# Two-layer transformer trunk with compressed, selected, windowed, sliding and latent attention

A Trainium2 kernel in Tile, and a series of changes to it. Each change is traced through the code, then its result is given.

For each of two layers, `first` and `second` project the normalised input, held transposed in `hT` as fp16 high and low parts, into queries, keys, values and latents with three-term matmuls. Attention runs as a list of `Unit` objects: `score` puts softmax numerators in an arena ring, `turn` transposes them on TensorE or by a DMA from a staging tile, and `values` accumulates into an "O" PSUM tile. `run` and `last_phase` lag the three steps behind each other and fill the gaps with projection, gate or weight work. All on-chip tiles come from one SBUF and one PSUM pool whose tags have fixed slot counts, and tracked reads and writes of each tile produce the semaphore waits. `last_phase` mixes the heads with the gate, multiplies by the output weights, adds the residual and, in the first layer, normalises the input of the next.

## The inputs

The reference program's inputs, by name, type and shape:

~~~text
x: float32 [1, 1024, 1024]
w_in: float32 [2, 1024, 2732]
w_out: float32 [2, 1024, 1024]
norm_pre: float32 [2, 1024]
norm_post: float32 [2, 1024]
cmp_pos: float32 [2, 2, 32, 64]
cmp_w1: float32 [2, 2, 2048, 128]
cmp_w2: float32 [2, 2, 128, 64]
mla_q_norm: float32 [2, 256]
mla_w_uq: float32 [2, 256, 384]
mla_kv_norm: float32 [2, 128]
mla_w_ukv: float32 [2, 128, 512]
swa_sinks: float32 [2, 8]
rel_bias: float32 [12, 32]
~~~

## The kernel

This version passes the check below.

~~~python
import math
from contextlib import ExitStack
import numpy as np
import concourse.bass as bass
import concourse.tile as tile
from concourse import mybir
from concourse._compat import with_exitstack
from concourse.masks import make_identity
F16 = mybir.dt.float16
F32 = mybir.dt.float32
AF = mybir.ActivationFunctionType
OP = mybir.AluOpType
T = 1024
D = 1024
DEPTH = 2
NT = T // 128
KT = D // 128
EPS = 1e-6
SW = 256.0
SQ = 16.0
SP = 256.0
SM = 16.0
SEVAC = SQ / SW
ALPHA = 0.125 / (SQ * SQ)
ALPHA_B = 96.0 ** -0.5 / (SQ * SQ)
OSCALE = 1.0 / (SP * SQ)
NC_CMP = T // 16 - 1
MASKED = -1e30 / ALPHA
L_A = 1151
L_W = 255
L_C = 383
L_M = 126
O_A = 0
O_W = O_A + L_A
O_C = O_W + L_W
O_M = O_C + L_C
L_ALL = O_M + 16 * L_M
def t5_bucket(dist):
    dist = np.maximum(dist, 0)
    large = 16 + (np.log(np.maximum(dist, 1).astype(np.float32) / np.float32(16))
                  / np.float32(math.log(512 / 16)) * np.float32(16)).astype(np.int32)
    return np.where(dist < 16, dist, np.minimum(large, 31))
def bucket_rows():
    d_a = 1023 - np.arange(L_A)
    d_w = 639 - np.arange(L_W)
    d_c = 255 - np.arange(L_C)
    b, m = np.meshgrid(np.arange(16), np.arange(L_M), indexing="ij")
    d_m = (16 * (63 - m) + b - 31).reshape(-1)
    rows = np.zeros((33, L_ALL), np.float32)
    col = 0
    for d, ok in ((d_a, d_a >= 0), (d_w, d_w < 512), (d_c, (d_c >= 0) & (d_c < 128)), (d_m, d_m >= 0)):
        r = np.where(ok, t5_bucket(d), 32)
        rows[r, col + np.arange(d.size)] = 1.0
        col += d.size
    return rows
def rope_rows():
    half = 16
    inv = np.float32(10000.0) ** (-np.arange(half, dtype=np.float32) / np.float32(half))
    ang = (np.arange(T, dtype=np.float32)[:, None] * inv[None, :]).astype(np.float32)
    c = np.cos(ang.astype(np.float64)).astype(np.float32).T * np.float32(SEVAC)
    s = np.sin(ang.astype(np.float64)).astype(np.float32).T * np.float32(SEVAC)
    r = np.stack([np.tile(np.concatenate([c, c]), (4, 1)), np.tile(np.concatenate([-s, s]), (4, 1))], axis=1)
    return r.reshape(128, 2, 2, 512).transpose(2, 0, 1, 3)
def causal_strip():
    p = np.arange(128)[:, None]
    c = np.arange(128)[None, :]
    return np.where(p - c >= 0, 0.0, -1e30 / ALPHA_B).astype(np.float32)
def row_mask():
    return (np.arange(128) >= 31).astype(np.float32).reshape(128, 1)
@with_exitstack
def trunk(ctx, tc, a, out):
    nc = tc.nc
    pool = ctx.enter_context(tc.tile_pool(name="sb", bufs=1))
    psum = ctx.enter_context(tc.tile_pool(name="ps", bufs=1, space=bass.MemoryType.PSUM))
    uid = [0]
    def sb(shape, dtype, tag, bufs=1):
        uid[0] += 1
        return pool.tile(shape, dtype, tag=tag, name=f"{tag}_{uid[0]}", bufs=bufs)
    def view(base, off, shape, dtype):
        size = math.prod(shape[1:])
        v = base[:shape[0], off:off + (size if dtype == F32 else size // 2)]
        if dtype != F32:
            v = v.bitcast(dtype)
        if len(shape) > 2:
            names = "abcd"[:len(shape) - 1]
            v = v.rearrange(f"p ({' '.join(names)}) -> p {' '.join(names)}", **dict(zip(names, shape[1:])))
        return v
    BUFS = {"S": 3, "T": 2, "O": 1, "J": 2}
    def ps(tag):
        uid[0] += 1
        return psum.tile([128, 512], F32, tag=tag, name=f"ps{tag}_{uid[0]}", bufs=BUFS[tag])
    def split(src, scale, hi, lo):
        nc.scalar.activation(hi, src, AF.Copy, scale=scale)
        nc.vector.scalar_tensor_tensor(lo, src, scale, hi, op0=OP.mult, op1=OP.subtract)
    def dma(o, i):
        nc.sync.dma_start(o, i)
    class Ring:
        def __init__(self, base, off, size, slot=1):
            self.base, self.off, self.size, self.slot, self.at, self.live = base, off, size, slot, 0, []
        def take(self, shape, dtype):
            n = math.prod(shape[1:])
            n = n if dtype == F32 else n // 2
            if self.at + n > self.size:
                self.at = 0
            assert all(b <= self.at or a >= self.at + n for a, b in self.live)
            self.live.append((self.at, self.at + n))
            at = self.off + self.at
            self.at += -(-n // self.slot) * self.slot
            return view(self.base, at, shape, dtype)
        def done(self):
            self.live.pop(0)
    arena = sb([128, 7168], F32, "arena")
    HL = ((0, 0), (0, 1), (1, 0))
    ident = sb([128, 128], F32, "ident")
    make_identity(nc, ident)
    half_neg = sb([128, 8], F32, "halfneg")
    nc.vector.memset(half_neg, -0.5)
    cstrip = sb([128, 128], F32, "cstrip")
    rmask = sb([128, 1], F32, "rmask")
    zero = sb([128, 1], F32, "zero")
    nc.vector.memset(zero, 0.0)
    rows_d = nc.dram_tensor("bias_rows", (12, L_ALL), F32, kind="Internal").ap()
    rep_a = nc.dram_tensor("bias_rows_a", (4, 128, O_C), F32, kind="Internal").ap()
    rep_c = nc.dram_tensor("bias_rows_c", (8, 128, L_C), F32, kind="Internal").ap()
    z_d = nc.dram_tensor("gate_rows", (T, D), F32, kind="Internal").ap()
    x1_d = nc.dram_tensor("x_mid", (T, D), F32, kind="Internal").ap()
    def turn_by_dma(o, i):
        nc.sync.dma_start_transpose(o, i)
    def rstd_of(dst, ss, scale, n):
        nc.vector.tensor_scalar(dst, ss, scale, EPS, op0=OP.mult, op1=OP.add)
        nc.gpsimd.tensor_tensor(dst, dst, half_neg[:, :n], op=OP.pow)
    def row_bc(src, l, n):
        return bass.AP(tensor=src.tensor, offset=src.offset + l * n, ap=[[0, 128], [1, n]])
    def rows_ap(h, off, ap):
        return bass.AP(tensor=rows_d.tensor, offset=rows_d.offset + h * L_ALL + off, ap=ap)
    def strip_ap(r, h, off, n):
        pitch = r.shape[2]
        return bass.AP(tensor=r.tensor, offset=r.offset + h * 128 * pitch + off + 127, ap=[[pitch - 1, 128], [1, n]])
    plan = []
    for l in range(DEPTH):
        plan += [(l, g, h) for g in (10, 0, 12, 13, 1, 11, 4, 5, 3, 2, 6, 7, 8, 9, 20, 21, 22, 23) for h in range(2)]
    loaded = {}
    pending = list(plan)
    SIZE = {10: 8 * 204, 11: 1536}
    def load_next():
        if not pending:
            return
        l, g, h = pending.pop(0)
        n = SIZE.get(g, 2048) // 2
        ws = sb([128, T], F32, "ringS", 3)
        if g < 10:
            src = a["w_in"][l, g]
        elif g == 10:
            src = a["w_v"][l]
        elif g == 11:
            src = a["w_up"][l]
        elif g < 20:
            src = a["cmp_w1"][l, g - 12]
        else:
            src = a["w_out"][l, :, (g - 20) * 2048:(g - 19) * 2048]
        dma(ws[:, :n], src[:, h * n:(h + 1) * n])
        loaded[l, g, h] = ws
    def split_half(l, g, h, hi, lo):
        n = SIZE.get(g, 2048) // 2
        ws = loaded.pop((l, g, h))
        split(ws[:, :n], SW, hi[:, h * n:(h + 1) * n], lo[:, h * n:(h + 1) * n])
    def split_into(l, g, hi, lo):
        for h in range(2):
            split_half(l, g, h, hi, lo)
            load_next()
    def bias_setup():
        relT = sb([33, 12], F32, "relT")
        nc.vector.memset(relT[32:33, :], MASKED)
        dma(relT[:32, :], a["relT"])
        nc.vector.tensor_scalar(relT[:32, :], relT[:32, :], 1.0 / ALPHA, None, op0=OP.mult)
        for c0 in range(0, L_ALL, 1024):
            n = min(1024, L_ALL - c0)
            oh = arena[:33, 2048 + c0 % 2048:2048 + c0 % 2048 + T]
            dma(oh[:, :n], a["buckets"][:, c0:c0 + n])
            rw = arena[:12, 4096 + c0 % 2048:4096 + c0 % 2048 + T]
            for s in range(0, n, 512):
                m = min(512, n - s)
                p = ps("S")
                nc.tensor.matmul(p[:12, :m], relT, oh[:, s:s + m], start=True, stop=True)
                nc.scalar.activation(rw[:, s:s + m], p[:12, :m], AF.Copy)
            dma(rows_d[:, c0:c0 + n], rw[:, :n])
        for h in range(4):
            dma(rep_a[h], rows_ap(h, 0, [[0, 128], [1, O_C]]))
        for h in range(8):
            dma(rep_c[h], rows_ap(4 + h, O_C, [[0, 128], [1, L_C]]))
    def normed(hT, xt, xn, gpre, t, hl=None):
        ss = sb([128, 1], F32, "ss", 3)
        nc.scalar.activation(xn, xt, AF.Square, accum_out=ss)
        rs = sb([128, 1], F32, "rs", 3)
        rstd_of(rs, ss, 1.0 / D, 1)
        nc.vector.scalar_tensor_tensor(xn, xt, rs, gpre, op0=OP.mult, op1=OP.mult)
        if hl is not None:
            split(xn, 1.0, hl[:, 0], hl[:, 1])
            for i in range(2):
                turn_by_dma(hT[:, i, :, t * 128:(t + 1) * 128], hl[:, i])
            return
        for h in range(2):
            p = ps("T")
            for k in range(4):
                c = (4 * h + k) * 128
                nc.tensor.transpose(p[:, k * 128:(k + 1) * 128], xn[:, c:c + 128], ident)
            split(p.rearrange("p (k t) -> p k t", k=4), 1.0, hT[:, 0, 4 * h:4 * h + 4, t * 128:(t + 1) * 128],
                  hT[:, 1, 4 * h:4 * h + 4, t * 128:(t + 1) * 128])
    def first_norm(hT):
        r = sb([128, 4128], F32, "R16")
        gpre = view(arena, 0, [128, D], F32)
        for t in range(NT):
            xt = view(r, 1024 * (t % 4), [128, D], F32)
            dma(xt, a["x"][t * 128:(t + 1) * 128, :])
            if t == 0:
                dma(gpre, row_bc(a["norm_pre"], 0, D))
            if t in (1, 2, 3):
                load_next()
            normed(hT, xt, sb([128, D], F32, ("x", "tmp")[t % 2]), gpre, t)
    class Layer:
        pass
    def project(L, wh, sub, c, p):
        w = wh.rearrange("p s (k c) -> p s k c", k=KT)
        for k in range(KT):
            for i, (x, y) in enumerate(HL):
                nc.tensor.matmul(p, w[:, x, k, sub * 128:(sub + 1) * 128], L.hT[:, y, k, c * 512:(c + 1) * 512],
                                 start=(k == 0 and i == 0), stop=(k == KT - 1 and i == 2))
    def by_token(L, wh, width, t, p):
        w = wh.rearrange("p s (k c) -> p s k c", k=KT)
        for k in range(KT):
            for i, (x, y) in enumerate(((0, 0), (1, 0), (0, 1))):
                nc.tensor.matmul(p, L.hT[:, y, k, t * 128:(t + 1) * 128], w[:, x, k, :width],
                                 start=(k == 0 and i == 0), stop=(k == KT - 1 and i == 2))
    def split_w(l, g, base=None):
        n = SIZE.get(g, 2048)
        wh = view(sb([128, 2048], F32, "W", 2) if base is None else base, 0, [128, 2, n], F16)
        split_into(l, g, wh[:, 0], wh[:, 1])
        return wh
    def parts_of(L, p, scale=SEVAC):
        L.ntmp += 1
        t = view(L.sz, 512 * (L.ntmp % 2), [128, 2, 512], F16)
        split(p, scale, t[:, 0], t[:, 1])
        return t
    def all_parts(L, p, c):
        if c == 0:
            L.npair += 1
            L.pair = view(L.sz if L.npair % 2 else sb([128, D], F32, "x"), 0, [128, 2, T], F16)
        cs = slice(c * 512, (c + 1) * 512)
        split(p, SEVAC, L.pair[:, 0, cs], L.pair[:, 1, cs])
        return L.pair if c else None
    def stack(L, p, dst, h, c):
        t = all_parts(L, p, c)
        if t is not None:
            dma(dst[0:64, h], t[:64, 0])
            dma(dst[64:128, h], t[:64, 1])
            dma(dst[64:128, h + 1], t[64:, 0])
            dma(dst[0:64, h + 1], t[64:, 1])
    def rope_table(c):
        t = view(sb([128, D], F32, "x"), 0, [128, 2, 512], F32)
        dma(t, a["rope"][c])
        return t
    def turned(u, us, v, vs, table):
        t = view(sb([128, D], F32, "tmp"), 0, [128, 2, 512], F32)[us]
        nc.vector.tensor_tensor(t[:, 0], u[us], table[us, 0], op=OP.mult)
        nc.vector.tensor_tensor(t[:, 1], v[vs], table[vs, 1], op=OP.mult)
        nc.vector.tensor_tensor(t[:, 0], t[:, 0], t[:, 1], op=OP.add)
        return t[:, 0]
    def latent_tile(L, p, n, xn):
        ss = sb([128, 1], F32, "ss", 3)
        nc.scalar.activation(xn, p, AF.Square, scale=1.0 / SW, accum_out=ss)
        rs = sb([128, 1], F32, "rs", 3)
        rstd_of(rs, ss, 1.0 / n, 1)
        nc.vector.tensor_scalar(xn, p, rs, 1.0 / SW, op0=OP.mult, op1=OP.mult)
    def gained(ps_, g, hi, lo):
        nc.scalar.activation(hi, ps_, AF.Copy, scale=g)
        nc.vector.scalar_tensor_tensor(lo, ps_, g, hi, op0=OP.mult, op1=OP.subtract)
    def compress(L, l, w0):
        xs = [view(L.r, 1040 * s, [128, 2, 16, 65], F16) for s in range(2)]
        pe = sb([128, 2, 16], F32, "pe")
        dma(pe, a["cmp_pos"][l])
        for s in range(2):
            split(pe[:, s], SQ, xs[s][:, 0, :, 64], xs[s][:, 1, :, 64])
        for c in range(2):
            p = ps("J")
            project(L, w0, 1, c, p)
            for s in range(2):
                v = p[64 * s:64 * s + 64].rearrange("p (c j o) -> p o j c", j=8, o=2)
                for o in range(2):
                    dst = xs[s][64 * o:64 * o + 64, :, :8, 32 * c:32 * c + 32]
                    split(v[:, o], SEVAC, dst[:, 0], dst[:, 1])
        return xs
    def compress_hidden(L, l, xs):
        hid = L.hid = sb([128, 2, 64], F32, "hid")
        nc.vector.memset(hid, 0.0)
        hb = sb([128, 2], F32, "hb")
        w2 = L.w2 = sb([128, 192], F32, "w2")
        dma(w2, a["cmp_w2"][l])
        for s in range(2):
            nc.vector.tensor_copy(xs[s][:, :, 8:, 0:64], xs[s][:, :, :8, 1:65])
            w1 = split_w(l, 12 + s, arena[:, 2048 * (s + 1):2048 * (s + 2)])
            p = ps("J")
            for j in range(16):
                for i, (x, y) in enumerate(HL):
                    nc.tensor.matmul(p[:, :65], w1[:, x, j * 128:(j + 1) * 128], xs[s][:, y, j, :],
                                     start=(j == 0 and i == 0), stop=(j == 15 and i == 2))
            nc.vector.tensor_scalar(hb[:, s:s + 1], p[:, 64:65], 1.0 / (SW * SQ), None, op0=OP.mult)
            nc.scalar.activation(hid[:, s, :NC_CMP], p[:, :NC_CMP], AF.Silu, bias=hb[:, s:s + 1], scale=1.0 / (SW * SQ))
    def compressed(L):
        hid, w2 = L.hid, L.w2
        L.KM = sb([128, 2, 64], F16, "KM")
        L.VM = sb([128, 2, 2, 64], F16, "VM")
        nc.vector.memset(L.VM, 0.0)
        p = ps("T")
        nc.tensor.matmul(p[:, :64], w2[:, :128], hid[:, 0], start=True, stop=True)
        split(p[:, :64], SQ, L.KM[:, 0], L.KM[:, 1])
        for half in range(2):
            nc.tensor.matmul(p[64 * half:64 * half + 64, 128:192], hid[:, 1], w2[:, 128:], start=True, stop=True)
        for half in range(2):
            r = slice(64 * half, 64 * half + 64)
            split(p[r, 128:192], SQ, L.VM[r, half, 0], L.VM[r, half, 1])
    def first(L, l, wv):
        L.ntmp = L.npair = 0
        L.sz = sb([128, D], F32, "sz", 2)
        r = L.r = sb([128, 4128], F32, "R16")
        L.ckv = view(r, 0, [128, 2, T], F16)
        L.nrm = view(r, 1024, [128, 2, 2, 512], F16)
        L.up = view(r, 2080, [128, 2, 1536], F16)
        L.xn = [view(r, 3616 + 256 * i, [128, 256], F32) for i in range(2)]
        L.V = sb([128, 2, NT, 192], F16, "V")
        L.G = sb([128, NT, 12], F32, "G")
        for t in range(NT):
            p = ps("J")
            by_token(L, wv, 204, t, p[:, :204])
            split(p[:, :192], SEVAC, L.V[:, 0, t], L.V[:, 1, t])
            nc.vector.tensor_copy(L.G[:, t], p[:, 192:204])
        w0 = split_w(l, 0)
        xs = compress(L, l, w0)
        L.KA = sb([128, 2, 2, T], F16, "KA")
        for c in range(2):
            cs = slice(c * 512, (c + 1) * 512)
            p = ps("J")
            project(L, w0, 0, c, p)
            t = all_parts(L, p, c)
        for w in range(2):
            for half in range(2):
                dma(L.KA[half * 64:half * 64 + 64, w], t[w * 64:w * 64 + 64])
        compress_hidden(L, l, xs)
        nc.scalar.activation(L.G, L.G, AF.Sigmoid, scale=1.0 / SW)
        for h in range(4):
            nc.vector.tensor_mul(L.G[:, 0, 3 * h:3 * h + 1], L.G[:, 0, 3 * h:3 * h + 1], rmask)
        L.stC = view(arena, 0, [128, 8, 256], F32)
        for h in range(8):
            dma(L.stC[:, h], strip_ap(rep_c, h, 0, 256))
        L.nsink = sb([128, 8], F32, "nsink")
        dma(L.nsink, row_bc(a["sinks"], l, 8))
        nc.vector.tensor_scalar(L.nsink, L.nsink, -1.0, None, op0=OP.mult)
        L.gcols = sb([128, 3], F32, "gcols")
        dma(L.gcols, a["lat_norm"][l])
        L.w1 = split_w(l, 1)
        L.KC = sb([128, 2, T], F16, "KC")
        L.KB = sb([96, 4, 2, T], F16, "KB")
        for c in range(2):
            cs = slice(c * 512, (c + 1) * 512)
            table = rope_table(c)
            p = ps("J")
            project(L, L.w1, 0, c, p)
            split(p[:64], SEVAC, L.KC[:64, 0, cs], L.KC[:64, 1, cs])
            v = turned(p, slice(64, 96), p, slice(96, 128), table)
            split(v, 1.0, L.KB[64:96, 0, 0, cs], L.KB[64:96, 0, 1, cs])
        dma(L.KC[64:], L.KC[:64])
        for h in range(1, 4):
            dma(L.KB[64:96, h], L.KB[64:96, 0])
        split_into(l, 11, L.up[:, 0], L.up[:, 1])
        w4 = split_w(l, 4)
        L.QC = sb([128, 8, T], F16, "QC")
        for s in range(2):
            for c in range(2):
                p = ps("J")
                project(L, w4, s, c, p)
                stack(L, p, L.QC, 2 * s, c)
            if s == 0:
                compressed(L)
    def second(L, l):
        up = L.up
        w1 = L.w1.rearrange("p s (k c) -> p s k c", k=KT)[:, :, :, 128:]
        held = {}
        def latent_turn(t):
            if t % 4 == 0:
                held["pt"] = ps("T")
            pt = held["pt"]
            nc.tensor.transpose(pt[:, t % 4 * 128:(t % 4 + 1) * 128], L.xn[t % 2][:, :128], ident)
            if t % 4 == 3:
                cs = slice(t // 4 * 512, (t // 4 + 1) * 512)
                gained(pt, L.gcols[:, 2:3], L.ckv[:, 0, cs], L.ckv[:, 1, cs])
        for t in range(NT):
            p = ps("J")
            tok = slice(t * 128, (t + 1) * 128)
            for k in range(KT):
                for i, (x, y) in enumerate(((0, 0), (1, 0), (0, 1))):
                    nc.tensor.matmul(p[:, :128], L.hT[:, y, k, tok], w1[:, x, k],
                                     start=(k == 0 and i == 0), stop=(k == KT - 1 and i == 2))
            latent_tile(L, p[:, :128], 128, L.xn[t % 2][:, :128])
            if t:
                latent_turn(t - 1)
            yield 1.4
        w5 = split_w(l, 5)
        for s in range(2):
            for c in range(2):
                p = ps("J")
                project(L, w5, s, c, p)
                stack(L, p, L.QC, 4 + 2 * s, c)
                if s == 0 and c == 0:
                    latent_turn(NT - 1)
                yield 5.2
        for i in range(2):
            for c in range(2):
                cs = slice(c * 512, (c + 1) * 512)
                p = ps("J")
                for k, (x, y) in enumerate(HL):
                    nc.tensor.matmul(p, up[:, x, 1024 + i * 128:1024 + (i + 1) * 128], L.ckv[:, y, cs],
                                     start=(k == 0), stop=(k == 2))
                t = all_parts(L, p, c)
                yield 0.7
            for w in range(2):
                dma(L.KB[:64, 2 * i + w], t[w * 64:w * 64 + 64])
        L.VB = sb([128, 2, NT, 256], F16, "VB")
        for t in range(NT):
            p = ps("J")
            for k, (x, y) in enumerate(HL):
                nc.tensor.matmul(p[:, :256], L.ckv[:, y, t * 128:(t + 1) * 128], up[:, x, 1280:1536],
                                 start=(k == 0), stop=(k == 2))
            split(p[:, :256], SEVAC, L.VB[:, 0, t], L.VB[:, 1, t])
            yield 0.4
        w3 = split_w(l, 3)
        L.QB = sb([96, 4, 2, T], F16, "QB")
        nrm = L.nrm
        def query_turn(t):
            pt = ps("T")
            ts = slice(t % 4 * 128, (t % 4 + 1) * 128)
            for k in range(2):
                nc.tensor.transpose(pt[:, k * 128:(k + 1) * 128], L.xn[t % 2][:, k * 128:(k + 1) * 128], ident)
            for k in range(2):
                gained(pt[:, k * 128:(k + 1) * 128], L.gcols[:, k:k + 1], nrm[:, 0, k, ts], nrm[:, 1, k, ts])
        def group(g):
            p = ps("J")
            for k in range(2):
                for i, (x, y) in enumerate(HL):
                    nc.tensor.matmul(p, up[:, x, k * 512 + g * 128:k * 512 + (g + 1) * 128], nrm[:, y, k],
                                     start=(k == 0 and i == 0), stop=(k == 1 and i == 2))
            return p
        def queries(c):
            cs = slice(c * 512, (c + 1) * 512)
            for g in range(2):
                t = parts_of(L, group(g))
                for w in range(2):
                    dma(L.QB[:64, 2 * g + w, :, cs], t[w * 64:w * 64 + 64])
                yield 1.3
            table = rope_table(c)
            t = parts_of(L, turned(group(2), slice(0, 128), group(3), slice(0, 128), table), 1.0)
            for h in range(4):
                dma(L.QB[64:96, h, :, cs], t[32 * h:32 * h + 32])
            yield 2.6
        for t in range(NT):
            p = ps("J")
            by_token(L, w3, 256, t, p[:, :256])
            latent_tile(L, p[:, :256], 256, L.xn[t % 2])
            if t:
                query_turn(t - 1)
            yield 2.8
            if t == 4:
                yield from queries(0)
        w2 = split_w(l, 2)
        L.QA = sb([128, 4, T], F16, "QA")
        for s in range(2):
            for c in range(2):
                p = ps("J")
                project(L, w2, s, c, p)
                stack(L, p, L.QA, 2 * s, c)
                if s == 0 and c == 0:
                    query_turn(NT - 1)
                yield 5.2
                if s == 0 and c == 1:
                    yield from queries(1)
    def gate_path(L, l):
        zs = sb([128, D], F32, "sz", 2)
        w = split_w(l, 6)
        for g in range(6, 10):
            nxt = split_w(l, g + 1) if g < 9 else None
            for t in range(NT if g < 9 else 2):
                gate_columns(L, w, g, t, zs)
                yield 2.6
            w, L.wz = nxt, w
        L.zs = zs
    def gate_columns(L, w, g, t, zs):
        q = t // 2
        zt = view(zs, q % 2 * 512, [128, 2, 256], F32)
        p = ps("J")
        by_token(L, w, 256, t, p[:, :256])
        nc.scalar.activation(zt[:, t % 2], p[:, :256], AF.Copy, scale=1.0 / SW)
        if t % 2:
            dma(z_d[q * 256:(q + 1) * 256, (g - 6) * 256:(g - 5) * 256].rearrange("(t p) c -> p t c", p=128), zt)
    def ttr(o, i0, i1, alpha, init, acc):
        nc.vector.tensor_tensor_reduce(o, i0, i1, -alpha, init, OP.add, OP.min, acc)
    def expo(b, mx, sm):
        nc.scalar.activation(b, b, AF.Exp, bias=mx, scale=-1.0, accum_out=sm)
    BIGF = 3.0e38
    def own(q, h, n, qt):
        return q[:, h:h + n, qt * 128:(qt + 1) * 128].bitcast(F32)
    class Unit:
        def __init__(self, L, kind, qt, h, group, last, rings):
            self.rings = rings
            self.by_dma = len(rings) > 2 and qt >= BY_DMA[kind]
            self.L, self.kind, self.qt, self.h, self.group, self.last = L, kind, qt, h, group, last
            nk = 128 * (qt + 1)
            self.weight = {"slc": nk, "win": min(nk, 640), "cmp": 200, "swa": min(2 * nk, 512), "mla": nk}[kind] + 200
        def score(u):
            L, qt, kind, g = u.L, u.qt, u.kind, u.group
            if "mx" not in g:
                g["mx"] = sb([128, 8], F32, "mx", 4)
                g["sm"] = sb([128, 6], F32, "sm", 4)
            mx, sm = g["mx"], g["sm"]
            qs = slice(qt * 128, (qt + 1) * 128)
            u.pv = []
            if kind == "cmp":
                if "cm" not in g["tile"]:
                    cm = g["tile"]["cm"] = view(L.r, 3072 + 256 * (qt % 2), [128, 4, 64], F32)
                    for i in range(8):
                        dma(cm[i * 16:(i + 1) * 16, :, :NC_CMP],
                            rows_ap(0, O_M + 63 - 8 * qt - i, [[L_M, 16], [L_ALL, 4], [1, NC_CMP]]))
                cm = g["tile"]["cm"]
                b = u.b = u.rings[0].take([128, 128], F32)
                p = ps("S")
                for j in range(2):
                    h = u.h + j
                    r = slice(j * 64, j * 64 + 64)
                    for s in range(2):
                        nc.tensor.matmul(p[:, r], L.QA[:, h, qs], L.KM[:, s], start=(s == 0), stop=(s == 1))
                    ttr(b[:, r], p[:, r], cm[:, h], ALPHA, BIGF, mx[:, 3 * j:3 * j + 1])
                    expo(b[:, r], mx[:, 3 * j:3 * j + 1], sm[:, 3 * j:3 * j + 1])
                    u.pv.append((0, 3 * j, L.VM[:, j]))
                return
            if kind == "swa":
                k0 = max(0, qt - 1)
                nk = 128 * (qt + 1 - k0)
                p = ps("S")
                b = u.b = u.rings[0].take([128, 2 * nk], F32)
                for j in range(2):
                    h = u.h + j
                    col = h % 4
                    r = slice(j * nk, j * nk + nk)
                    for s in range(2):
                        nc.tensor.matmul(p[:, r], L.QC[:, h, qs], L.KC[:, s, k0 * 128:k0 * 128 + nk],
                                         start=(s == 0), stop=(s == 1))
                    ttr(b[:, r], p[:, r], L.stC[:, h, 256 - nk:], ALPHA, L.nsink[:, h:h + 1], mx[:, col:col + 1])
                    expo(b[:, r], mx[:, col:col + 1], sm[:, col:col + 1])
                    for i in range(nk // 128):
                        u.pv.append((len(u.pv), col, L.V[:, :, k0 + i, 128:192]))
                return
            h = u.h
            runs = [(max(0, qt - 3), qt + 1)]
            if qt > 3:
                runs.append((0 if kind != "win" else qt - 4, qt - 3))
            if kind == "mla":
                alpha, col, mid = ALPHA_B, h, 4 + h
                pairs = [(L.QB[:, h, x, qs], L.KB[:, h, y]) for x, y in HL]
            else:
                w = 0 if kind == "slc" else 1
                alpha, col, mid = ALPHA, 3 * (h % 2) + 1 + w, 6 + h % 2
                pairs = [(L.QA[:, h, qs], L.KA[:, w, s]) for s in range(2)]
            todo = []
            c = 0
            b = u.b = u.rings[0].take([128, sum(128 * (k1 - k0) for k0, k1 in runs)], F32)
            for k0, k1 in runs:
                n = 128 * (k1 - k0)
                p = ps("S")
                for i, (q, k) in enumerate(pairs):
                    nc.tensor.matmul(p[:, :n], q, k[:, k0 * 128:k1 * 128], start=(i == 0), stop=(i == len(pairs) - 1))
                if kind == "mla":
                    f = n if k1 <= qt else n - 128
                    cut = [(0, f, zero.to_broadcast([128, f]))] * (f > 0)
                    cut += [(f, 128, cstrip)] * (f < n)
                elif k1 > qt:
                    cut = [(0, n, L.stA[:, h, 768 - n:])]
                elif kind == "win":
                    cut = [(0, 128, L.stA[:, h, :128])]
                else:
                    f = n - 128
                    cut = [(0, f, L.stA[:, h, 128:129].to_broadcast([128, f]))] * (f > 0)
                    cut += [(f, 128, L.stA[:, h, 128:256])]
                for o, m, strip in cut:
                    todo.append((c + o, m, p[:, o:o + m], strip))
                for k in range(k0, k1):
                    v = L.VB[:, :, k, h * 64:(h + 1) * 64] if kind == "mla" else L.V[:, :, k, w * 64:(w + 1) * 64]
                    u.pv.append((len(u.pv), col, v))
                c += n
            init = BIGF
            for i, (o, m, src, strip) in enumerate(todo):
                acc = mx[:, col:col + 1] if i == len(todo) - 1 else mx[:, mid:mid + 1]
                ttr(b[:, o:o + m], src, strip, alpha, init, acc)
                init = acc
            expo(b[:, :c], mx[:, col:col + 1], sm[:, col:col + 1])
        def turn(u):
            n = u.b.shape[1] // 128
            u.pt = u.rings[1].take([128, 2, n, 128], F16)
            if u.by_dma:
                hl = view(u.rings[2](u), 0, [128, 2, 128 * n], F16)
                split(u.b, SP, hl[:, 0], hl[:, 1])
                turn_by_dma(u.pt.rearrange("p s k q -> p (s k) q"), hl.rearrange("p s k -> p (s k)"))
                u.rings[0].done()
                return
            for g in range(0, n, 4):
                m = min(4, n - g)
                p = ps("T")
                for i in range(m):
                    nc.tensor.transpose(p[:, i * 128:(i + 1) * 128], u.b[:, (g + i) * 128:(g + i + 1) * 128], ident)
                split(p[:, :m * 128].rearrange("p (k t) -> p k t", k=m), SP, u.pt[:, 0, g:g + m], u.pt[:, 1, g:g + m])
            u.rings[0].done()
        def values(u):
            g = u.group
            if "O" not in g:
                g["O"] = ps("O")
            last = {key: n for n, (_, key, _) in enumerate(u.pv)}
            seen = set()
            for n, (i, key, v) in enumerate(u.pv):
                for j, (x, y) in enumerate(HL):
                    nc.tensor.matmul(g["O"][:, key * 64:(key + 1) * 64], u.pt[:, x, i, :], v[:, y],
                                     start=(key not in seen and j == 0), stop=(last[key] == n and j == 2))
                seen.add(key)
            u.rings[1].done()
            if u.last:
                getattr(u, "end_" + u.last)()
        def end_swa(u):
            L, g = u.L, u.group
            h0 = u.h // 4 * 4
            sm, mx = g["sm"][:, :4], g["mx"][:, :4]
            e = sb([128, 4], F32, "es", 2)
            nc.vector.tensor_sub(e, mx, L.nsink[:, h0:h0 + 4])
            nc.scalar.activation(e, e, AF.Exp)
            nc.vector.tensor_add(sm, sm, e)
            rc = sb([128, 6], F32, "rc", 3)
            nc.vector.reciprocal(rc[:, :4], sm)
            nc.vector.tensor_scalar(rc[:, :4], rc[:, :4], OSCALE, None, op0=OP.mult)
            nc.vector.tensor_tensor(own(L.QC, h0, 4, u.qt), g["O"][:, :256].rearrange("p (k d) -> p k d", d=64),
                                    rc[:, :4].unsqueeze(2).to_broadcast([128, 4, 64]), op=OP.mult)
        def end_win(u):
            L, g = u.L, u.group
            h0 = u.h // 2 * 2
            rc = sb([128, 6], F32, "rc", 3)
            nc.vector.reciprocal(rc, g["sm"])
            nc.vector.scalar_tensor_tensor(rc, rc, OSCALE, L.G[:, u.qt, 3 * h0:3 * h0 + 6], op0=OP.mult, op1=OP.mult)
            t = sb([128, D], F32, "tmp")[:, :384]
            tv = t.rearrange("p (h b d) -> p h b d", h=2, b=3)
            nc.vector.tensor_tensor(t.rearrange("p (k d) -> p k d", d=64),
                                    g["O"][:, :384].rearrange("p (k d) -> p k d", d=64),
                                    rc.unsqueeze(2).to_broadcast([128, 6, 64]), op=OP.mult)
            nc.gpsimd.tensor_tensor(tv[:, :, 0], tv[:, :, 0], tv[:, :, 1], op=OP.add)
            for j in range(2):
                nc.gpsimd.tensor_tensor(own(L.QA, h0 + j, 1, u.qt), tv[:, j:j + 1, 0], tv[:, j:j + 1, 2], op=OP.add)
        def end_mla(u):
            L, g, qt = u.L, u.group, u.qt
            sz = g["sz"]
            rc = sb([128, 6], F32, "rc", 3)
            nc.vector.reciprocal(rc[:, :4], g["sm"][:, :4])
            nc.vector.tensor_scalar(rc[:, :4], rc[:, :4], OSCALE, None, op0=OP.mult)
            for h in range(4):
                s = sz[:, 256 + h * 64:256 + (h + 1) * 64]
                nc.vector.scalar_tensor_tensor(s, g["O"][:, h * 64:(h + 1) * 64], rc[:, h:h + 1], s,
                                               op0=OP.mult, op1=OP.mult)
    BY_DMA = {"cmp": NT, "slc": 3, "win": 3, "swa": 1, "mla": 0}
    def run(units, filler, total, lag_t, lag_v):
        whole = sum(u.weight for u in units) or 1
        done = spent = 0.0
        more = True
        n = len(units)
        for i in range(n + lag_v):
            if i < n:
                units[i].score()
                done += units[i].weight
            if 0 <= i - lag_t < n:
                units[i - lag_t].turn()
            if 0 <= i - lag_v < n:
                units[i - lag_v].values()
            while more and spent < total * done / whole:
                w = next(filler, None)
                more = w is not None
                spent += w or 0
        for _ in filler:
            pass
    def swa_units(L):
        r = []
        part = sb([128, D], F32, "sz", 2)
        def hl(u):
            return part[:, 256 * (u.h % 4):256 * (u.h % 4) + 512]
        rings = Ring(arena, 2048, 2560), Ring(arena, 4608, 2560), hl
        for hg in (0, 4):
            for qt in range(NT):
                g = {}
                r.append(Unit(L, "swa", qt, hg, g, None, rings))
                r.append(Unit(L, "swa", qt, hg + 2, g, "swa", rings))
        return r
    def nsa_units(L):
        r = []
        parts = {"slc": [sb([128, D], F32, "sz", 2), sb([128, D], F32, "stage_slc")],
                 "win": [sb([128, D], F32, "KC"), sb([128, 640], F32, "stage_win")]}
        def hl(u):
            return parts[u.kind][u.h % 2]
        rings = Ring(arena, 0, 3584), Ring(arena, 3584, 3584), hl
        for qt in range(NT):
            tile = {}
            for h in (0, 2):
                g = {"tile": tile}
                r.append(Unit(L, "cmp", qt, h, g, None, rings))
                for j in range(2):
                    r.append(Unit(L, "slc", qt, h + j, g, None, rings))
                    r.append(Unit(L, "win", qt, h + j, g, "win" if j else None, rings))
        return r
    def third(L, l):
        L.r = sb([128, 4128], F32, "R16")
        L.stA = view(L.r, 0, [128, 4, 768], F32)
        for i in range(2):
            nc.vector.memset(view(L.r, 3072 + 256 * i, [128, 4, 64], F32)[:, :, 63:], MASKED)
        for h in range(4):
            dma(L.stA[:, h, :128], strip_ap(rep_a, h, O_W, 128))
            dma(L.stA[:, h, 128:], strip_ap(rep_a, h, O_A + 384, 640))
    AHEAD = 2
    ZDONE = NT - 3
    def last_phase(L, l, x_src, x_dst):
        mts = [view(arena, 1024, [128, 2, KT, 128], F16), sb([128, 2, KT, 128], F16, "V")]
        hT = None
        if l + 1 < DEPTH:
            gpre = view(arena, 0, [128, D], F32)
            dma(gpre, row_bc(a["norm_pre"], l + 1, D))
        r = sb([128, 4128], F32, "R16")
        wo = [view(r, 2048 * i, [128, 2, 2, D], F16) for i in range(2)]
        gpost = sb([128, D], F32, "KC")
        dma(gpost, row_bc(a["norm_post"], l, D))
        def weights():
            halves = [(l, 20 + i, h) for i in range(4) for h in range(2)] + [(l + 1, 10, h) for h in range(2)]
            for n, (li, g, h) in enumerate(halves):
                if li == l:
                    if n == 2 * len(wo):
                        wo.append(view(sb([128, 2048], F32, "W", 2), 0, [128, 2, 2, D], F16))
                    w = wo[g - 20].rearrange("p s k c -> p s (k c)")
                elif li < DEPTH:
                    if h == 0:
                        nxt["wv"] = view(sb([128, 2048], F32, "KA"), 0, [128, 2, SIZE[10]], F16)
                    w = nxt["wv"]
                if li < DEPTH:
                    split_half(li, g, h, w[:, 0], w[:, 1])
                if n in (5, 8):
                    nxt["hl", n == 8] = view(sb([128, T], F32, "ringS", 3), 0, [128, 2, D], F16)
                else:
                    load_next()
                yield
        nxt = {}
        rings = Ring(arena, 2048, 3072, T), Ring(arena, 5120, 2048, T)
        turn_at, values_at = 1, 2
        if l + 1 == DEPTH:
            turn_at, values_at = 1, 4
            rings = rings[0], Ring(arena, 5120, 2048)
        tiles = [{} for _ in range(NT)]
        units = []
        def room(qt):
            if l + 1 < DEPTH or qt < 2:
                return rings
            if "room" not in nxt:
                spare = sb([128, 8192], F32, "HT")
                def hl(u):
                    return spare[:, 4096 + 2048 * (u.h % 2):]
                nxt["room"] = Ring(spare, 0, 4096, T), hl
            return (rings[0],) + nxt["room"]
        n = 4 * NT
        def gate(qt):
            sz = tiles[qt]["sz"] = sb([128, D], F32, "sz", 2)
            dma(sz, z_d[qt * 128:(qt + 1) * 128, :])
            nc.scalar.activation(sz, sz, AF.Silu)
            for c, q, h in ((0, L.QA, 4), (512, L.QC, 8)):
                s = sz[:, c:c + 64 * h].rearrange("p (k d) -> p k d", d=64)
                nc.gpsimd.tensor_tensor(s, s, own(q, 0, h, qt), op=OP.mult)
        def mixed(qt):
            g = tiles[qt]
            hl = nxt["hl", 0]
            split(g["sz"], SM, hl[:, 0], hl[:, 1])
            g["mt"] = mts[qt % 2]
            turn_by_dma(g["mt"].rearrange("p s k q -> p (s k) q"), hl.rearrange("p s k -> p (s k)"))
        def product(qt, q):
            g = tiles[qt]
            h = q // 2
            cs = slice(h * 512, (h + 1) * 512)
            if q == 0:
                g["y"] = sb([128, D], F32, "tmp")
                g["ss"] = sb([128, 2], F32, "ssy", 3)
                g["x"] = sb([128, D], F32, "x")
                dma(g["x"], x_src[qt * 128:(qt + 1) * 128, :])
            if q % 2 == 0:
                g["p"] = ps("J")
            p = g["p"]
            for k in range(4 * (q % 2), 4 * (q % 2) + 4):
                for i, (x, w) in enumerate(HL):
                    nc.tensor.matmul(p, g["mt"][:, x, k], wo[k // 2][:, w, k % 2, cs],
                                     start=(k == 0 and i == 0), stop=(k == KT - 1 and i == 2))
            if q % 2:
                y = g["y"][:, cs]
                nc.vector.tensor_tensor(y, p, gpost[:, cs], op=OP.mult)
                nc.scalar.activation(p, p, AF.Square, scale=D ** -0.5, accum_out=g["ss"][:, h:h + 1])
        def outcome(qt):
            g = tiles[qt]
            xt, y, ss = g["x"], g["y"], g["ss"]
            rs = sb([128, 1], F32, "rs", 3)
            nc.vector.tensor_scalar(rs, ss[:, 0:1], ss[:, 1:2], EPS * (SM * SW) ** 2, op0=OP.add, op1=OP.add)
            nc.gpsimd.tensor_tensor(rs, rs, half_neg[:, :1], op=OP.pow)
            nc.vector.scalar_tensor_tensor(xt, y, rs, xt, op0=OP.mult, op1=OP.add)
            dma(x_dst[qt * 128:(qt + 1) * 128, :], xt)
            if hT is not None:
                normed(hT, xt, y, gpre, qt, nxt["hl", 1])
        prep = weights()
        gate(0)
        for i in range(n + values_at + AHEAD + 5):
            if i < n:
                if i % 4 == 0:
                    qt = i // 4
                    units += [Unit(L, "mla", qt, h, tiles[qt], "mla" if h == 3 else None, room(qt)) for h in range(4)]
                units[i].score()
            if 0 <= i - turn_at < n:
                units[i - turn_at].turn()
            if 0 <= i - values_at < n:
                units[i - values_at].values()
            if i + 2 < NT:
                gate_columns(L, L.wz, 9, i + 2, L.zs)
            if i == ZDONE and l + 1 < DEPTH:
                hT = sb([128, 2, KT, T], F16, "HT")
            if i % 4 == 2 and i // 4 + 1 < NT:
                gate(i // 4 + 1)
            next(prep, None)
            if i in (0, 6):
                next(prep, None)
            t, j = divmod(i - values_at - 3, 4)
            if j == 0 and 0 <= t < NT:
                mixed(t)
            t, j = divmod(i - values_at - 3 - AHEAD, 4)
            if 0 <= t < NT:
                product(t, j)
            if j == 0 and 0 < t <= NT:
                outcome(t - 1)
        for _ in range(2):
            load_next()
        return hT, nxt.get("wv")
    hT = sb([128, 2, KT, T], F16, "HT")
    first_norm(hT)
    dma(cstrip, a["causal"])
    dma(rmask, a["row_mask"])
    bias_setup()
    wv = view(sb([128, 2048], F32, "KA"), 0, [128, 2, SIZE[10]], F16)
    split_into(0, 10, wv[:, 0], wv[:, 1])
    for l in range(DEPTH):
        L = Layer()
        L.hT = hT
        first(L, l, wv)
        run(swa_units(L), second(L, l), 80.0, 2, 4)
        third(L, l)
        run(nsa_units(L), gate_path(L, l), 75.0, 2, 4)
        hT, wv = last_phase(L, l, a["x"] if l == 0 else x1_d, x1_d if l < DEPTH - 1 else out)
def lay_out(inp):
    f = {k: np.asarray(v) for k, v in inp.items()}
    w = f["w_in"]
    o = np.cumsum([0, 256, 384, 12, 256, 128, 32, 512, 128, 1024])
    aq, akv, ag, bcq, bckv, bkr, cq, ckv, z = [np.arange(o[i], o[i + 1]) for i in range(9)]
    kv = [akv[64 * i:64 * i + 64] for i in range(6)]
    swap = np.concatenate([bkr[16:], bkr[:16]])
    groups = [np.concatenate([kv[2], kv[4], kv[0], kv[1]]),
              np.concatenate([ckv[:64], bkr, swap, bckv]),
              aq, bcq, cq[:256], cq[256:], z[:256], z[256:512], z[512:768], z[768:]]
    cols = np.stack(groups)
    def by_partition(m):
        n = m.shape[-1]
        return np.ascontiguousarray(m.reshape(DEPTH, KT, 128, n).transpose(0, 2, 1, 3).reshape(DEPTH, 128, KT * n))
    d = {"x": f["x"].reshape(T, D)}
    d["w_in"] = np.stack([by_partition(w[:, :, c]) for c in cols], axis=1)
    d["w_v"] = by_partition(w[:, :, np.concatenate([kv[3], kv[5], ckv[64:], ag])])
    d["w_out"] = by_partition(f["w_out"])
    uq = f["mla_w_uq"].reshape(DEPTH, 256, 4, 96)
    uq = np.concatenate([uq[..., :64].reshape(DEPTH, 256, 256), uq[..., 64:].reshape(DEPTH, 256, 128),
                         np.roll(uq[..., 64:], 16, axis=-1).reshape(DEPTH, 256, 128)], axis=-1).reshape(DEPTH, 2, 128, 512)
    uq = uq.transpose(0, 2, 1, 3).reshape(DEPTH, 128, 1024)
    ukv = f["mla_w_ukv"].reshape(DEPTH, 128, 4, 128)
    d["w_up"] = np.concatenate([uq, ukv[..., :64].reshape(DEPTH, 128, 256),
                                ukv[..., 64:].reshape(DEPTH, 128, 256)], axis=-1)
    d["lat_norm"] = np.concatenate([f["mla_q_norm"].reshape(DEPTH, 2, 128), f["mla_kv_norm"].reshape(DEPTH, 1, 128)],
                                   axis=1).transpose(0, 2, 1)
    d["cmp_w1"] = f["cmp_w1"].reshape(DEPTH, 2, 16, 128, 128).transpose(0, 1, 3, 2, 4).reshape(DEPTH, 2, 128, 2048)
    w2 = f["cmp_w2"]
    d["cmp_w2"] = np.concatenate([w2[:, 0], w2[:, 0], w2[:, 1]], axis=-1)
    d["cmp_pos"] = f["cmp_pos"].reshape(DEPTH, 2, 16, 128).transpose(0, 3, 1, 2)
    d["norm_pre"] = f["norm_pre"]
    d["norm_post"] = f["norm_post"]
    d["sinks"] = f["swa_sinks"]
    d["relT"] = f["rel_bias"].T
    d["buckets"] = bucket_rows()
    d["rope"] = rope_rows()
    d["causal"] = causal_strip()
    d["row_mask"] = row_mask()
    return {k: np.ascontiguousarray(v) for k, v in d.items()}
_INS = ['x', 'w_in', 'w_out', 'norm_pre', 'norm_post', 'cmp_pos', 'cmp_w1', 'cmp_w2', 'mla_q_norm', 'mla_w_uq',
        'mla_kv_norm', 'mla_w_ukv', 'swa_sinks', 'rel_bias']
_OUTS = [((1, 1024, 1024), 'float32')]
def kernel(**inputs):
    import concourse.bacc as _bacc
    from concourse.bass_utils import run_bass_kernel_spmd as _run
    nc = _bacc.Bacc("TRN2", target_bir_lowering=False, num_devices=1, dynamic_dma_scratch_size=1024)
    arrays, aps = {}, {}
    for name, v in lay_out({k: inputs[k] for k in _INS}).items():
        arrays[f"in_{name}_dram"] = v
        aps[name] = nc.dram_tensor(f"in_{name}_dram", v.shape, mybir.dt.from_np(v.dtype), kind="ExternalInput").ap()
    out = nc.dram_tensor("out_0_dram", _OUTS[0][0], F32, kind="ExternalOutput").ap()
    with tile.TileContext(nc) as tc:
        trunk(tc, aps, out.rearrange("b t d -> (b t) d"))
    r = _run(nc, [arrays], core_ids=[0])
    return r.results[0]["out_0_dram"]
~~~

## The check

Each version is built for the chip and then run in the instruction-level simulator with its race detector on. The run must end, and the outputs must be finite and agree with the reference within bounds. A version can fail by a data race (a PSUM bank conflict among them), a semaphore race, a deadlock, NaN or inf, wrong values, a read of memory that it has not written, or a refusal by the build. The simulator fills memory that was never written with NaN and refuses most reads of bytes that still belong to an earlier tile. Tile gives a tile its slot at its first write; tiles of one tag take their slots in the order in which the code first writes them, while other ready work may be reordered; a deadlock over slots is found when the kernel is built.

## Change 1, to the kernel above

~~~diff
--- before.py
+++ after.py
@@ -700,10 +700,10 @@
         return r
     def nsa_units(L):
         r = []
-        parts = {"slc": [sb([128, D], F32, "sz", 2), sb([128, D], F32, "stage_slc")],
-                 "win": [sb([128, D], F32, "KC"), sb([128, 640], F32, "stage_win")]}
+        part = sb([128, D], F32, "sz", 2)
+        part2 = sb([128, D], F32, "KC")
         def hl(u):
-            return parts[u.kind][u.h % 2]
+            return part if u.kind == "slc" else part2
         rings = Ring(arena, 0, 3584), Ring(arena, 3584, 3584), hl
         for qt in range(NT):
             tile = {}
~~~

In `nsa_units`, one staging tile per kind, `part` for "slc" and `part2` for "win", replaces the two alternating by head parity. Two things are to be checked: whether each `split` into a staging tile waits until the previous unit's `turn_by_dma` has read it, and whether `part2` takes the "KC" slot only after the last read of `L.KC` and holds the widest "win" unit.

`BY_DMA` is 3 for "slc" and "win", so in each layer 20 units of each kind, `qt` 3 to 7 over four heads, pass through their staging tile. `split` writes `hl` from the Scalar and Vector engines, and `turn_by_dma` reads it on the sync queue. Both are views of one tracked tile, so the next unit's writes form a write-after-read pair with that transpose and wait for its completion semaphore. The Trainium skill (DMA: Bandwidth & Descriptors) states that the full count means all data has landed. The transpose itself waits only on earlier work, such as its own `split` and older accesses of its `u.pt` range.

`L.KC` is read by the "swa" scores, all issued by the first `run` before `nsa_units` is called. A slot is released after every accessor of its tile, so the first "win" `split` follows the last of those matmuls. Each tile of the tag takes 4096 bytes. A "win" unit spans at most 4 + 1 key tiles, 640 columns, hence 640 of `part2`'s 1024 words; "slc" at `qt` 7 fills exactly the 1024 of `part`.

Verdict: it passes the check.

Result: the version passed the check.

## Change 2, to the kernel above

~~~diff
--- before.py
+++ after.py
@@ -654,8 +654,7 @@
                                     g["O"][:, :384].rearrange("p (k d) -> p k d", d=64),
                                     rc.unsqueeze(2).to_broadcast([128, 6, 64]), op=OP.mult)
             nc.gpsimd.tensor_tensor(tv[:, :, 0], tv[:, :, 0], tv[:, :, 1], op=OP.add)
-            for j in range(2):
-                nc.gpsimd.tensor_tensor(own(L.QA, h0 + j, 1, u.qt), tv[:, j:j + 1, 0], tv[:, j:j + 1, 2], op=OP.add)
+            nc.gpsimd.tensor_tensor(own(L.QA, h0, 2, u.qt), tv[:, :, 0], tv[:, :, 2], op=OP.add)
         def end_mla(u):
             L, g, qt = u.L, u.group, u.qt
             sz = g["sz"]
~~~

The change replaces the two per-head gpsimd adds that end `end_win` with one add covering both heads. Two things are to be checked: whether `own(L.QA, h0, 2, u.qt)` matches `tv[:, :, 0]` and `tv[:, :, 2]` in shape and head order, and whether every score matmul that reads those `L.QA` columns as queries is ordered before the write.

`own(L.QA, h0, 2, u.qt)` takes two heads and 128 fp16 columns and bitcasts them to [128, 2, 64] fp32 with a head step of 512 words. `tv` views 384 columns as (h b d) with `h=2, b=3`, so `tv[:, :, 0]` and `tv[:, :, 2]` are also [128, 2, 64], with a head step of 192. `h0` is even, and "cmp", "slc" and "win" of head `h0 + j` use keys `3 * j`, `3 * j + 1` and `3 * j + 2`. Index j therefore means the same head in output and inputs, and one add covers the same 128 words per partition.

Five units of the group read these columns: one "cmp" for both heads, then "slc" and "win" per head. Each score goes through `u.b` and `u.pt` into its key of `g["O"]`, and `end_win` multiplies all six keys into `t` before the adds. The data chain thus puts all those score matmuls before the write, which the tracked write-after-read dependency also demands. The other head pair and the other token tiles use disjoint `L.QA` columns.

Verdict: it passes the check.

Result: the version passed the check.

## Change 3, to the kernel above

~~~diff
--- before.py
+++ after.py
@@ -409,8 +409,6 @@
                 p = ps("J")
                 project(L, w5, s, c, p)
                 stack(L, p, L.QC, 4 + 2 * s, c)
-                if s == 0 and c == 0:
-                    latent_turn(NT - 1)
                 yield 5.2
         for i in range(2):
             for c in range(2):
~~~

The change removes the call `latent_turn(NT - 1)` made in `second` after the first `w5` product. Two things are to be checked: whether both 512-token halves of `L.ckv` are written by `gained` before the `L.KB` and `L.VB` matmuls read them, and whether the last `held["pt"]` receives all four transposes and gives back its "T" slot.

The loop `for t in range(NT)` calls `latent_turn(t - 1)` under `if t`, so the argument runs from 0 to 6. `gained` stands under `if t % 4 == 3`, which holds only at 3, with `cs` 0 to 511. Argument 7 came from the removed call alone, so no latent is written to columns 512 to 1023 of `L.ckv`.

The second `held["pt"]` receives the transposes for 4, 5 and 6 in columns 0 to 383 and has no reader. Its release needs only those three accessors, so its "T" slot returns and nothing stalls.

The `L.KB` matmuls with `c` = 1 and the `L.VB` matmuls with `t` 4 to 7 still read the missing half. It lies at words 256 to 511 and 768 to 1023 of `L.r`. `xs[0]`, 1040 words from offset 0, filled all of them in `compress` and `compress_hidden`. The reads are therefore of initialised, finite bytes, but these are compression inputs. MLA keys and values for tokens 512 to 1023 come out wrong, and so do the output rows that attend to them.

Verdict: it gives wrong values.

Result: the version gave wrong values.

~~~text
output 0 (1, 1024, 1024): relative error 7.913e-01 (under 2e-2 is asked for); farthest at (0, 719, 469): -5.688154697418213 for 3.7640509605407715
~~~

## Change 4, to the kernel above

~~~diff
--- before.py
+++ after.py
@@ -476,11 +476,7 @@
                 p = ps("J")
                 project(L, w2, s, c, p)
                 stack(L, p, L.QA, 2 * s, c)
-                if s == 0 and c == 0:
-                    query_turn(NT - 1)
                 yield 5.2
-                if s == 0 and c == 1:
-                    yield from queries(1)
     def gate_path(L, l):
         zs = sb([128, D], F32, "sz", 2)
         w = split_w(l, 6)
~~~

The change removes the calls `query_turn(NT - 1)` and `queries(1)` from the `w2` loop at the end of `second`. Two things are to be checked: whether `L.QB` is written for all 1024 tokens before the "mla" units' `score` reads it, and whether the last token tile in `L.xn` reaches `nrm` before any `group` that needs it.

`L.QB` is [96, 4, 2, T], and its only writers are the DMAs in `queries(c)`, each limited to `cs = slice(c * 512, (c + 1) * 512)`. `queries(0)` runs at `t == 4` and fills columns 0 to 511. The removed line held the only call of `queries(1)`, so columns 512 to 1023 have no writer for any head or part. Layer 0's tile is the first of tag "QB", so nothing has been stored there before.

In the token loop `query_turn` runs for 0 to 6. Tile 7 stays in `L.xn[1]`, and `nrm` columns 384 to 511 keep tile 3. Every `group` call belongs to `queries(0)`, after `query_turn(3)` and before `query_turn(4)`, so no `group` needs tile 7 or reads the mixture.

The break is at the reader. In `last_phase`, units 0 to 15 use only written query columns. Unit 16, `qt` 4 and head 0, forms `pairs` from `L.QB[:, h, x, qs]` with `qs` 512 to 639. No write exists for that matmul to wait on, and it loads never-written memory as its query operand.

Verdict: it reads memory that it has not written, or goes out of bounds.

Result: the version read memory that it had not written, or went out of bounds.

~~~text
RuntimeError: Attempt to read data for sbuf tensor QB_225_1929 (id: 135) accessed memory that's uninitialized
~~~

## Change 5, to the kernel above

~~~diff
--- before.py
+++ after.py
@@ -906,7 +906,7 @@
 def kernel(**inputs):
     import concourse.bacc as _bacc
     from concourse.bass_utils import run_bass_kernel_spmd as _run
-    nc = _bacc.Bacc("TRN2", target_bir_lowering=False, num_devices=1, dynamic_dma_scratch_size=1024)
+    nc = _bacc.Bacc("TRN2", target_bir_lowering=False, num_devices=1)
     arrays, aps = {}, {}
     for name, v in lay_out({k: inputs[k] for k in _INS}).items():
         arrays[f"in_{name}_dram"] = v
~~~

The change drops `dynamic_dma_scratch_size=1024` from the `Bacc` call, so the DMA scratch takes its default size. Two things are to be checked: whether all tags of pool `sb`, each at its largest shape times its `bufs`, fit in the SBUF left beside the default scratch, and whether the DMAs, all issued through `nc.sync`, are correct independently of that scratch's size.

Pool `sb` is opened once for the whole kernel, so every tag keeps its largest shape times `bufs`. Per partition, "HT" takes 32,768 bytes, "arena" 28,672, "R16" 16,512 and "W" 2 × 8,192. "KB", "QC" and "QB" take 16,384 each, and "KA", "VB" and "QA" 8,192 each. "ringS" takes 3 × 4,096 and "sz" 2 × 4,096; "x", "tmp", "KC" and "stage_slc" take 4,096 each, "V" 6,144 and "stage_win" 2,560. These sum to 213,632. The small tags, padded to 32 bytes, add 4,544, for 218,176 in all.

The Trainium skill (SBUF — State Buffer) gives 224 KiB per partition, less 16 KiB of DMA-descriptor scratch: 212,992 bytes. With a 1,024-byte scratch, up to 228,352 remained.

All transfers go through `nc.sync.dma_start` or `nc.sync.dma_start_transpose`. The Trainium skill (DMA: Bandwidth & Descriptors) says that hardware-generated descriptors use no SBUF ring, so their correctness does not depend on the scratch. The space does: the pool exceeds about 208 KiB by more than 5,000 bytes, and its allocation cannot be placed.

Verdict: the build refuses it.

Result: the version was refused by the build.

~~~text
ValueError: Not enough space for pool "sb" with 213.0625 kb per partition, max_allocated=0 in MemoryType.SB. There was 207.8740234375 kb per partition left
  Pool allocated at kernel.py:73
  line 916, in kernel: trunk(tc, aps, out.rearrange("b t d -> (b t) d"))
~~~
